# A change to a kernel

A Trainium2 kernel in Tile. Each change is traced through the code before it is run; then its result is given, and at the end why.

## The inputs

From the reference program:

~~~python
D_MODEL = 1024
BATCH = 1
SEQ = 256
DEPTH = 2
CHUNK = 64
N_MIXERS = 2
MIX_WIDTH = D_MODEL // 2
SGU_CHUNK = 128
SGU_HEADS = 4
SGU_HEAD_DIM = MIX_WIDTH // SGU_HEADS
CONV_WIDTH = 3
N_MEM = 256
XA_HEADS = 4
XA_HEAD_DIM = MIX_WIDTH // XA_HEADS
N_EXPERTS = 16
N_GROUPS = 4
GROUP_SIZE = N_EXPERTS // N_GROUPS
TOP_K = 2
D_EXPERT = D_MODEL // 2
N_A = (DEPTH + 1) // 2
N_B = DEPTH // 2
ALPHA = (2 * DEPTH) ** 0.25
BETA = (8 * DEPTH) ** -0.25
LN_EPS = 1e-5
GLA_HEADS = 4
GLA_DK = 64
GLA_DV = 128
GLA_GATE_RANK = 16
GLA_GATE_TEMP = 16.0
GLA_CHUNK = 64
DIFF_HEADS = 4
DIFF_DK = 64
DIFF_DV = 128
N_BUCKETS = 32
MAX_DISTANCE = 128
MLA_HEADS = 16
MLA_Q_LORA = 256
MLA_KV_LORA = 128
MLA_NOPE = 64
MLA_ROPE = 32
MLA_DV = 64
ROPE_THETA = 10000.0
D_FF = 2816
N_EXPERTS_2 = 8
Q_BLOCK = 128
DEEPNORM_ALPHA = (2 * DEPTH) ** 0.25
DEEPNORM_BETA = (8 * DEPTH) ** -0.25
N_EVEN = (DEPTH + 1) // 2
N_ODD = DEPTH // 2
EVEN_IN = sum(EVEN_IN_WIDTHS)
ODD_OUT = MLA_HEADS * MLA_DV
def setup_inputs(seed=0):
    out = dict(first_inputs(seed))
    for name, value in second_inputs(seed + 1).items():
        if name != "x":
            out[name + "_2"] = value
    return out
def setup_inputs(seed=0):
    import zlib
    import numpy as np
    out = dict(_drawn_inputs(seed))
    spreads = {}
    factors = {'sgu_ln_g': 3.819,
     'sgu_b': 3.033,
     'gla_gate_up_2': 2.756,
     'gla_gate_bias_2': 5.897,
     'gla_norm_gain_2': 8.0,
     'diff_norm_gain_2': 8.0,
     'mla_q_norm_gain_2': 8.0,
     'mla_kv_norm_gain_2': 8.0}
    for name, (base, spread) in spreads.items():
        noise = np.random.default_rng([zlib.crc32(name.encode()), seed]).standard_normal(out[name].shape)
        drawn = base * np.exp(spread * noise) if base else spread * noise
        out[name] = jnp.asarray(drawn.astype(out[name].dtype))
    for name, factor in factors.items():
        out[name] = (out[name] * factor).astype(out[name].dtype)
    return out
~~~

## The kernel

This version passes the check below. Parts that the changes do not touch are left out, as marked.

~~~python
from contextlib import ExitStack
import numpy as np
import concourse.bass as bass
import concourse.tile as tile
from concourse import mybir
from concourse._compat import with_exitstack
F32 = mybir.dt.float32
F32R = mybir.dt.float32r
BF = mybir.dt.bfloat16
I32 = mybir.dt.int32
AF = mybir.ActivationFunctionType
OP = mybir.AluOpType
AX = mybir.AxisListType
ET = mybir.EngineType
PSUM = bass.MemoryType.PSUM
DRAM = bass.MemoryType.DRAM
D = 1024
T = 256
ALPHA = 4.0 ** 0.25
E1, F1, CAP1 = 16, 512, 64
E2, F2, CAP2 = 8, 2816, 128
NSL = F2 // 256
N_RAW, N_HL = 12, 6
# ... lines 24 to 32 stand in the diff
    0, 128, 256, 384, 512, 640, 672, 673, 674, 678, 686)
C_N = 687
P_GLA, P_DIFF, P_Q, P_KV, P_CONV, P_LAM, P_N = 0, 1, 2, 4, 5, 17, 21
def half(i, n=128):
    return slice(i * n, i * n + n)
class Stream:
    def __init__(self, k, chunks, ahead=1, limit=None, room=None):
        self.k, self.chunks, self.ahead = k, chunks, ahead
        self.p_raw, self.p_hl, self.small = room or k.p_raw, k.p_hl, room is not None
        self.loaded, self.done, self.pos, self.pool, self.deep = 0, 0, 0, [], 0
        self.raw, self.ready, self.room = [], [], {}
        self.limit = len(chunks) if limit is None else limit
    def load(self, upto, parts=1):
        k = self.k
        while self.loaded < min(upto, len(self.chunks)):
            src, halves, whole = self.chunks[self.loaded]
            if whole == "narrow":
                raw = k.p_c.tile([128, int(1024 * halves)], F32, name="narrow")
            elif whole == "hl":
                raw = self.p_hl.tile([128, int(1024 * halves)], F32, name="whl", tag="whl")
            else:
                raw = self.p_raw.tile([128, int(1024 * halves)], F32, name="raw", tag="raw")
            src = src() if callable(src) else src
            n = int(1024 * halves) // parts
            for i in range(parts):
                k.nc.sync.dma_start(raw[:, half(i, n)], src[:, half(i, n)])
            self.raw.append((raw, halves, whole))
            self.loaded += 1
    def _split(self):
        k, nc = self.k, self.k.nc
        if self.small:
            src, halves, whole = self.chunks[self.done]
        else:
            self.load(self.done + 1)
            raw, halves, whole = self.raw.pop(0)
        room = self.room.pop(self.done, None)
        self.done += 1
        out, raws = [], []
        n = min(1024, int(1024 * halves))
        for h in range(max(1, int(halves))):
            if self.small:
                r = self.p_raw.tile([128, 1024], F32, name="raw", tag="raw")
# ... lines 75 to 77 left out
            raws.append(r)
            if whole:
                out.append((r, None))
                continue
            hl = room[h] if room else self.p_hl.tile([128, 2, 1024], F32R, name="whl", tag="whl")
            hi, lo = hl[:, 0, :n], hl[:, 1, :n]
            nc.scalar.activation(hi, r, AF.Copy)
            on = nc.gpsimd if h >= 2 - (self.pool[self.done - 1] if self.pool else 0) else nc.vector
            on.tensor_tensor(lo, r, hi, op=OP.subtract)
            out.append((hi, lo))
        self.ready.append((out, raws))
# ... lines 89 to 95 stand in the diff
        self.raws = [r[:, half(j, cols)] for r in raws for j in range(r.shape[-1] // cols)]
        for hi, lo in ready:
            for j in range(hi.shape[-1] // cols):
                s = half(j, cols)
                out.append((hi[:, s], lo[:, s] if lo is not None else None))
        return out
    def prepare(self, n):
        while self.done < min(self.pos + n, self.limit):
            self._split()
    def allow(self, limit):
        self.limit = limit
class Banks:
    def __init__(self, k, banks, pool=None, tags=None):
        self.k, self.banks, self.pool, self.tags, self.n = k, banks, pool, tags, 0
    def tile(self, shape, dt, name, tag=None):
        if self.pool is not None and tag not in self.tags:
            return self.pool.tile(shape, dt, name=name, tag=tag)
        self.n += 1
        return self.k.p_ps.tile(shape, dt, name=name, tag=f"b{self.banks[self.n % len(self.banks)]}")
class Begin:
    def __init__(self, k, stream, limit=None):
        self.k, self.stream, self.limit = k, stream, limit
    def allow(self):
        if self.limit is not None:
            self.stream.allow(self.limit)
    def load(self):
        self.allow()
        self.w = [self.stream.get(256, ahead=0)]
    def more(self):
        self.w.append(self.stream.get(256, ahead=0))
    def mul(self, xt, t, which=(0, 1)):
        k = self.k
        if t == 0:
            pool = Banks(k, (2, 3))
            self.ps = [pool.tile([128, 2, 256], F32, name="begin") for i in range(2)]
            for part in range(2):
                for i in which:
                    for b, (wh, wl) in enumerate(self.w[i]):
                        for x, w in (((xt[0], wh), (xt[0], wl)), ((xt[1], wh),))[part]:
                            k.mm(self.ps[i][:, t], x[:, b, half(t)], w, w is wh and part == b == 0, part == 1 and b == 7)
# ... lines 136 to 138 left out
class BeginWhole(Begin):
    def __init__(self, *args, low=False, all=False):
        super().__init__(*args)
        self.low, self.all = low, all
    def last(self, xf):
        if self.low:
            self.low = Banks(self.k, (0, 1)).tile([128, 256], F32, name="low")
# ... lines 146 to 156 left out
    def __init__(self, k, stream, mt, form, dst, limit=None):
# ... lines 158 to 174 left out
class Kern:
    def __init__(self, ctx, tc, a, upto):
        self.ctx, self.tc, self.nc, self.a, self.upto = ctx, tc, tc.nc, a, upto
        nc = self.nc
        def pool(name, bufs, **kw):
            return ctx.enter_context(tc.tile_pool(name=name, bufs=bufs, **kw))
# ... lines 181 to 184 left out
        self.p_xt = pool("xt", 1)
        self.p_s = pool("small", 2)
        self.p_d = pool("dram", 1, space=DRAM)
        self.p_ps = pool("banks", 1, space=PSUM)
# ... lines 189 to 196 left out
        self.ident = c[:, C_ID:C_ID + 128]
# ... lines 198 to 203 left out
        src = a["rb"]
# ... lines 205 to 214 left out
        self.nc.vector.tensor_tensor(lo, src, hi, op=OP.subtract)
    def warm(self, n, src=None):
        src = self.bf if src is None else src
        ps = self.p_ps.tile([128, 256], F32, name="warm", tag="b3")
        for i in range(n):
            self.mm(ps, src[:, 0:128], src, True, True)
    def mm(self, out, lhsT, rhs, start, stop):
        self.nc.tensor.matmul(out, lhsT, rhs, start=start, stop=stop, skip_group_check=True)
    def mm3(self, out, pairs, start=True, stop=True):
        n = len(pairs)
        for i, ((sh, sl), (mh, ml)) in enumerate(pairs):
# ... lines 226 to 231 left out
    def pair(self, out, jobs, start=True, stop=True):
# ... lines 233 to 235 left out
    def quad(self, out, jobs, start=True, stop=True):
# ... lines 237 to 241 left out
        self.nc.scalar.activation(yh, ps, AF.Copy, scale=gate)
        self.nc.vector.scalar_tensor_tensor(yl, ps, gate, yh, op0=OP.mult, op1=OP.subtract)
        return yh, yl
    def rows(self, x, k, s=slice(None)):
        return x[0][:, k, s], None if x[1] is None else x[1][:, k, s]
    def lin_a(self, w, xt, ps, t, order=None):
        self.mm3(ps, [(self.rows(xt, k, half(t)), w[k]) for k in (order or range(len(w)))])
    def lin_b(self, w, xt, ps, nb=2):
# ... lines 250 to 252 left out
    def new_xt(self):
        xh = self.p_xt.tile([128, 8, 256], F32R, name="xh", tag="xh")
        xl = self.p_xt.tile([128, 8, 256], F32R, name="xl", tag="xl")
        return xh, xl
    def xt_room(self, h):
        return self.p_xt.tile([128, 2, 1024], F32R, name=f"room{h}", tag="xh" if h == 0 else "xl")
    def raw_room(self, h):
        return self.p_raw.tile([128, 2, 1024], F32R, name=f"room{h}", tag="raw")
    def load_act(self, src, xt, stream=None):
        raw = self.p_raw.tile([128, 8, 256], F32, name="xraw", tag="raw")
# ... lines 263 to 268 left out
    def load_ln(self, i, gb=None, by=None):
        if gb is None:
            gb = self.p_raw.tile([128, 2, D], F32, name="lngb", tag="raw")
            gb = gb[:, 0], gb[:, 1]
        src = self.a["lnp"]
        for j in range(2):
            (by or self.nc.sync).dma_start(gb[j], bass.AP(tensor=src.tensor, offset=src.offset + (2 * i + j) * D, ap=[[0, 128], [1, D]]))
        return gb
    def newton(self, rs, v, g, y, t):
# ... lines 278 to 280 left out
        one = v.shape[-1] == 1
# ... lines 282 to 300 left out
        for step in self.newton(out, v, g, y, t):
# ... lines 302 to 318 left out
        held = {}
# ... lines 320 to 343 left out
    def out_proj(self, stream, cat, x, pp, ln, room, begin, order=None, free=False):
        nc = self.nc
        gb = None if free else self.load_ln(ln)
        pre = self.p_x.tile([128, 2, D], F32, name="pre", tag="x")
# ... lines 348 to 358 left out
        if free:
            gb = self.load_ln(ln, [self.p_c.tile([128, D], F32, name="lngb", tag=t) for t in ("lng", "lnb")], nc.scalar)
# ... lines 361 to 366 left out
        def norm(t, *more):
            rs, ms[t] = self.ln_rs(st[:, t])
            self.weave(rs, [lambda: None] + [lambda q=q: first(t, q // 2) if q % 2 == 0 else None for q in range(8)], *more)
# ... lines 370 to 384 left out
    def ln_banks(self, pre, src, gb, pp, begin=None, add=None):
# ... lines 386 to 402 left out
        one = lambda t: [lambda: None] + [lambda q=q: first(t, q // 2) if q % 2 == 0 else None for q in range(8)]
# ... lines 404 to 427 left out
        nc.vector.tensor_reduce(nm, src, axis=AX.X, op=OP.max, negate=True)
# ... lines 429 to 440 left out
        ps = pp.tile([128, 2, 256], F32, name="sc", tag="at")
# ... lines 442 to 457 left out
        ps = {}
# ... lines 459 to 481 left out
    def proj(self, stream, xt, pp, form, dst, j, func=AF.Copy):
        ps = pp.tile([128, 2, 256], F32, name="zps", tag="mm")
# ... lines 484 to 507 left out
        src = a["sgu_gb"]
# ... lines 509 to 614 left out
    def logits(self, stream, xt, pool, pp, n, tag, between=None):
        ps = pp.tile([128, 256], F32, name="rps", tag="mm")
        self.narrow(stream, [x.bitcast(F32) for x in xt], ps, 4)
        self.order(False)
        if between is not None:
# ... lines 620 to 622 left out
        ps = pp.tile([128, 2, n], F32, name="rpt", tag="mm")
# ... lines 624 to 642 left out
    def positions(self, pool, pp, mask, n):
# ... lines 644 to 646 left out
        ps = pp.tile([128, 3, n], F32, name="posps", tag="mm")
        st, on = self.bf[:, 0:128], self.bf[:, 128:256]
# ... lines 649 to 653 left out
        pm = pool.tile([128, 2, n], F32, name="pm")
        nc.vector.scalar_tensor_tensor(pm, ps[:, 0:2, :], 1.0, mask, op0=OP.add, op1=OP.mult)
        nc.vector.tensor_scalar(pm, pm, -1.0, None, op0=OP.add)
        cnt = pool.tile([128, n], F32, name="cnt")
        nc.vector.tensor_copy(cnt, ps[:, 2, :])
        return pm, cnt
    def most(self, pool, cnt):
        big = pool.tile([128, 1], F32, name="big")
        self.nc.vector.tensor_reduce(big, cnt, axis=AX.X, op=OP.max)
        bigi = pool.tile([128, 1], I32, name="bigi")
        self.nc.vector.tensor_copy(bigi, big)
        return bigi
    def token_split(self, x):
        h = self.p_xt.tile([128, 2, D], F32R, name="xth", tag="xh")
        lo = self.p_xt.tile([128, 2, D], F32R, name="xtl", tag="xl")
        for q in range(2):
            for t in range(2):
# ... lines 671 to 677 stand in the diff
            for t in range(2):
                if isinstance(e, int):
                    src = m[:, t, e:e + 1].to_broadcast([128, 128])
                else:
                    src = pool.tile([128, 4, 32], F32, name="slsp", tag="slsp", bufs=1)
# ... lines 683 to 689 stand in the diff
        nc.vector.scalar_tensor_tensor(scr, ps[:, 1, :], 1.0, sT.bitcast(F32), op0=OP.mult, op1=OP.mult, accum_out=gs)
        return sT, gs
    def route1(self, pool, pp, ps):
        nc = self.nc
        sh = [128, 2, 4, 4]
        flat = lambda t: t.rearrange("p t g e -> p t (g e)")
        sc = pool.tile(sh, F32, name="sc")
        self.sigmoid = nc.scalar.activation(flat(sc), ps, AF.Sigmoid)
        sel = pool.tile(sh, F32, name="sel")
        nc.vector.tensor_tensor(flat(sel), flat(sc), self.rbb[:, None, :].to_broadcast([128, 2, E1]), op=OP.add)
        m1, o1 = self.first_max(pool, sel, C_DESC4, sh, "a")
        nc.vector.scalar_tensor_tensor(sel, o1, -1e30, sel, op0=OP.mult, op1=OP.add)
        m2, o2 = self.first_max(pool, sel, C_DESC4, sh, "b")
        nc.vector.tensor_tensor(m1, m1, m2, op=OP.add)
        _, og = self.first_max(pool, m1, C_DESC4, [128, 2, 4], "g")
# ... lines 705 to 707 left out
        cb = pool.tile([128, 2, E1], F32, name="cb")
        nc.vector.tensor_tensor(cb, flat(sc), mask, op=OP.mult)
        s = pool.tile([128, 2], F32, name="gsum")
        nc.vector.tensor_reduce(s, cb, axis=AX.X, op=OP.add)
        nc.vector.reciprocal(s, s)
        nc.vector.tensor_tensor(cb, cb, s[:, :, None].to_broadcast([128, 2, E1]), op=OP.mult)
        pm, cnt = self.positions(pool, pp, mask, E1)
        return cb, pm, cnt
    def turned_hidden(self, h, hh, hl, g, u, pg, tag, after=None):
        nc = self.nc
        with ExitStack() as st:
            if after is not None:
                st.enter_context(self.tc.issue_after(after.ins))
            nc.scalar.activation(h, g, AF.Silu)
        nc.vector.tensor_tensor(h, h, u, op=OP.mult)
        ps = pg.tile([128, 2, 256], F32, name="tb", tag=tag)
        for j in range(2):
            for t in range(2):
                nc.tensor.transpose(ps[:, j, half(t)], h[:, t, half(j)], self.ident)
        self.split(hh, hl, ps)
    def dense1(self, stream, xt, wt, e, halves, acc, pool, pg, py, began=None):
        nc = self.nc
        whole = xt[1] is None
        for f in halves:
# ... lines 732 to 734 left out
            if began is not None:
                began.mul(xt, 1, (1,))
                self.turned_hidden(h, hh, hl, *began.ps, pg, "rg", self.sigmoid)
            else:
                g = []
                for i in range(2):
                    ps = pg.tile([128, 2, 256], F32, name="rg", tag="rg")
                    self.lin_b(stream.get(256), xt, ps)
# ... lines 743 to 756 left out
    def moe1(self, layer, stream, x, xt, fill, began, begin):
        nc, tc = self.nc, self.tc
        pre = self.p_x.tile([128, 2, D], F32, name="pre", tag="x")
        part = lambda e: e == 0 and fill is None
        with ExitStack() as st:
            pool = st.enter_context(tc.tile_pool(name=f"moe{layer}", bufs=1))
            with ExitStack() as st2:
# ... lines 764 to 767 left out
                cb, pm, cnt = self.route1(pool, pp, lg)
# ... lines 769 to 774 left out
                else:
                    dp = st2.enter_context(tc.tile_pool(name=f"d{layer}", bufs=1))
                    pg = st2.enter_context(tc.tile_pool(name=f"dg{layer}", bufs=4, space=PSUM))
# ... lines 778 to 782 left out
            bank = lambda t, c: ya[t][c]
            with ExitStack() as st2:
                w2 = st2.enter_context(tc.tile_pool(name=f"moew{layer}", bufs=2))
                pg, pp = Banks(self, (0, 1)), Banks(self, (2, 3))
                xe, slots, hs, ys = {}, {}, {}, {}
                lo, up = half(0, 64), half(1, 64)
                def gather(es):
                    n = 4
                    S = w2.tile([128, 2, 4, CAP1], F32R, name="S", tag="S", bufs=1)
                    for t in range(2):
                        nc.vector.tensor_tensor(S[:, t, :n], self.iota[:, None, :CAP1].to_broadcast([128, n, CAP1]),
                                                pm[:, t, es[0]:es[0] + n, None].to_broadcast([128, n, CAP1]), op=OP.is_equal)
                    xs = w2.tile([128, 8, 4, CAP1], F32, name="xe", tag="xe", bufs=1)
                    for i, e in enumerate(es):
                        xe[e] = xs[:, :, i]
                    for k in range(8):
                        ps = pp.tile([128, 4, CAP1], F32, name="gps", tag="mm")
                        for i, src in enumerate((xth, xtl)):
                            for t in range(2):
                                self.mm(ps[:, :n], src[:, t, half(k)], S[:, t, :n], i == t == 0, i == t == 1)
                        if k % 2:
                            nc.vector.tensor_copy(xs[:, k, :n], ps[:, :n])
                        else:
                            nc.scalar.activation(xs[:, k, :n], ps[:, :n], AF.Copy)
# ... lines 807 to 822 left out
                def hidden(e, h):
# ... lines 824 to 832 left out
                def down(e):
# ... lines 834 to 839 left out
                    ys[e] = self.slot_out([self.p_c.tile([128, 512], F32R, name="sy", tag=t) for t in ("lng", "lnb")], ps, slots[e][1])
                def scatter(e):
                    for t in range(2):
                        for c in range(2):
                            if e == 0:
                                self.mm(ya[t][c], self.ident, pre[:, t, half(c, 512)], True, False)
                        for i in range(2):
                            for c in range(2):
                                r = half(c, 64)
                                self.mm(ya[t][c], slots[e][0][r, half(t)], ys[e][i][r, :], False, e == E1 - 1 and i == 1)
                    del slots[e], ys[e]
                for e in range(E1 + 1):
# ... lines 852 to 861 left out
                    if e == E1:
                        begin.load()
                        gb = self.load_ln(2 * layer + 1)
# ... lines 865 to 869 left out
    def turned(self, x, pg, tag, whole=False):
# ... lines 871 to 883 left out
        self.nc.vector.tensor_scalar(w, pm, float(cap), None, op0=OP.is_ge)
        self.nc.vector.tensor_tensor(w, w, cb, op=OP.mult)
        return w
    def rest1(self, layer, bank, x, cb, pm, bigi, part):
        nc, tc = self.nc, self.tc
        rv = nc.values_load(bigi[0:1, 0:1], engines=BRANCH, min_val=0, max_val=T)
        with tc.If(rv > CAP1):
            with ExitStack() as st:
                p1 = st.enter_context(tc.tile_pool(name=f"rest{layer}", bufs=1))
                pg, py = Banks(self, (0, 1)), Banks(self, (2, 3))
                room = st.enter_context(tc.tile_pool(name=f"rr{layer}", bufs=2))
# ... lines 895 to 915 left out
        ps = pp.tile([128, 512], F32, name="bps", tag="mm")
        nc.tensor.matmul(ps, rb, self.oh, start=True, stop=True)
# ... lines 918 to 931 left out
    def spread(self, ps, rs, i):
        for t in range(2):
            self.nc.tensor.transpose(ps[:, half(t)], rs[:, i, t:t + 1].to_broadcast([128, 128]), self.ident)
    def even(self, stream, x, xt, began, begin, pool, pp):
# ... lines 936 to 950 left out
        two = [self.p_raw.tile([128, 2, 1024], F32, name=f"room{i}", tag="raw") for i in range(2)]
# ... lines 952 to 968 left out
        def gates():
            ps, tmp = [], [w(), w()]
            for d in range(2):
                ps.append(pp.tile([128, 2, 256], F32, name="glps", tag="at"))
# ... lines 973 to 1010 left out
        def states(b):
            kv = {}
            ps = [pp.tile([128, 3, 128], F32, name="kvps", tag="at") for par in range(2)]
            jobs = [[(d, ck) for d in range(2) for ck in orders[d] if ck % 2 == par] for par in range(2)]
# ... lines 1015 to 1030 left out
        at = {}
        def gla_attn(b):
# ... lines 1033 to 1038 left out
            for h in range(2):
                at[2 * b + h] = pool.tile([128, 2, 2, 128], F32, name="attn", tag="w", bufs=self.nw)
                nc.vector.tensor_tensor(at[2 * b + h], ps[h], msk[:, :, None, :].to_broadcast([128, 2, 2, 128]), op=OP.mult)
        def gla_out(b):
            ps = [pp.tile([128, 256], F32, name="ogps", tag="at") for h in range(2)]
            for t in range(2):
# ... lines 1045 to 1047 left out
                jobs = [(d, ck, ck - 1 if d == 0 else 2 - ck) for d in range(2) for ck in (2 * t, 2 * t + 1)]
                jobs = [j for j in jobs if j[2] >= 0]
# ... lines 1050 to 1146 left out
    def gate_up(self, stream, xt, pool, pg, began=None):
# ... lines 1148 to 1151 left out
            h = pool.tile([128, 2, 256], F32, name="fh", tag="fh")
# ... lines 1153 to 1158 left out
            ps = pg.tile([128, 2, 256], F32, name="fgu", tag="fgu")
# ... lines 1160 to 1163 left out
        h = pool.tile([128, 2, 256], F32, name="fh", tag="fh")
        hh = pool.tile([128, 2, 256], F32R, name="fhh", tag="fhh")
        hl = pool.tile([128, 2, 256], F32R, name="fhl", tag="fhl")
# ... lines 1167 to 1176 left out
    def swiglu(self, stream, xt, pool, pg, ya, began=None, n=NSL):
# ... lines 1178 to 1184 left out
    def four(self, pool):
        return [[pool.tile([128, 512], F32, name=f"fy{t}{h}") for h in range(2)] for t in range(2)]
    def ffn(self, stream, x, xt, began, begin, ln):
        nc, tc = self.nc, self.tc
        pre = self.p_x.tile([128, 2, D], F32, name="pre", tag="x")
        with ExitStack() as st:
            pool = st.enter_context(tc.tile_pool(name="ffn", bufs=2))
            py = st.enter_context(tc.tile_pool(name="ffny", bufs=1, space=PSUM))
# ... lines 1193 to 1195 left out
            gb = self.load_ln(ln)
# ... lines 1197 to 1200 left out
    def odd(self, stream, x, xt, began, begin, pool, pp):
# ... lines 1202 to 1204 left out
        hl = pool.tile([128, 2, 3, 256], F32R, name="room0")
# ... lines 1206 to 1214 left out
        def norm(dst, src, n):
            sums = self.p_s.tile([128, 2], F32, name="rmss")
            sq = pool.tile([128, 2, 256], F32, name="sq", tag="w", bufs=self.nw)
            for t in range(2):
                nc.scalar.activation(sq[:, t, :n], src[:, t], AF.Square, accum_out=sums[:, t:t + 1])
            rs = self.p_s.tile([128, 2], F32, name="rmr2")
            self.rsqrt(rs, sums, 1.0 / n, 1e-6)
            for t in range(2):
                nc.scalar.activation(dst[:, t], src[:, t], AF.Copy, scale=rs[:, t:t + 1])
# ... lines 1224 to 1236 left out
        ps = turn(krt)
# ... lines 1238 to 1299 left out
        return self.out_proj(stream, catT, x, pp, 6, room, begin, free=True)
    def route2(self, pool, w2, pp, ps):
# ... lines 1302 to 1310 left out
        pm, cnt = self.positions(pool, pp, both, E2)
# ... lines 1312 to 1315 left out
        gt = w2.tile(sq, F32, name="gt", tag="sel", bufs=1)
# ... lines 1317 to 1322 left out
        idx = pool.tile([128, n], F32, name="idx")
        nc.vector.tensor_reduce(idx, gt, axis=AX.X, op=OP.add)
        idxi = pool.tile([128, n], I32, name="idxi")
        nc.vector.tensor_copy(idxi, idx)
# ... lines 1327 to 1334 left out
        cb = pool.tile(sh, F32, name="cb")
        nc.vector.tensor_tensor(cb, o1, w1.to_broadcast(sh), op=OP.mult)
        nc.vector.tensor_tensor(lg, o2, ex.to_broadcast(sh), op=OP.mult)
        nc.vector.tensor_tensor(cb, cb, lg, op=OP.add)
        out = [cb, pm]
        sh = [128, 2, n, n]
        tmp = w2.tile(sh, F32, name="permt", tag="sT", bufs=1)
        for name, src, less in (("pms", pm, float(CAP2)), ("cbs", cb, 0.0)):
# ... lines 1343 to 1347 left out
            out.append(o)
        full = pool.tile([128, E2], F32, name="cap")
        nc.vector.memset(full[:, 0:1], float(CAP2 + CAP3))
        cap = full[:, 1:]
        nc.vector.tensor_scalar(cap, rank, float(HEAVY) - 0.5, float(CAP2 - CAP1), op0=OP.is_lt, op1=OP.mult)
        mid = pool.tile([128, n], F32, name="mid")
        nc.vector.tensor_scalar(mid, rank, float(SMALL) - 0.5, float(CAP1 - CAP3), op0=OP.is_lt, op1=OP.mult)
        nc.vector.scalar_tensor_tensor(cap, mid, float(CAP3), cap, op0=OP.add, op1=OP.add)
        over = pool.tile([128, E2], F32, name="over")
        nc.vector.tensor_tensor(over, cnt, full, op=OP.subtract)
        nc.vector.tensor_scalar(over, over, 0.0, None, op0=OP.max)
        return (*out, full, self.most(pool, over))
    def index2(self, r):
        idx, regs = self.ranked
        if r not in regs:
# ... lines 1363 to 1376 stand in the diff
            out += [("up", *j)] if j else []
            out += [("down", *turned)] if turned else []
            turned = None
            if last is not None:
                if isinstance(last[0], int):
                    turned = last
                out.append(("hid" if turned else "down", *last))
            out += [("more", *j)] if j else []
            last = j
        return out
    def chunks2(self, jobs):
        w = self.a["w_moe2"]
        def chunk(r, j):
            if r is None or r == FIRST:
# ... lines 1391 to 1393 left out
            return (lambda: w[bass.ds(self.index2(r), 1), j].rearrange("o p f -> (o p) f")), 2, r >= HEAVY
        c = []
        for step, r, s in self.steps2(jobs):
            if step == "up":
                c += [chunk(r, 2 * s), chunk(r, 2 * s + 1)]
            elif step == "down":
                c.append(chunk(r, 2 * NSL + s))
        return c
    def moe2(self, stream, x, xt, began, ln, out):
        nc, tc = self.nc, self.tc
        pre = self.p_x.tile([128, 2, D], F32, name="pre", tag="x")
        with ExitStack() as st:
            pool = st.enter_context(tc.tile_pool(name="m2", bufs=1))
            w2 = st.enter_context(tc.tile_pool(name="m2w", bufs=2))
            p0 = st.enter_context(tc.tile_pool(name="m2y0", bufs=1, space=PSUM))
            pg, early = Banks(self, (0, 1)), Banks(self, (0, 1))
            lg = self.logits(stream, xt, w2, early, E2, "fh")
            cb, pm, pms, cbs, cap, over = self.route2(pool, w2, early, lg)
            for t in range(2):
                nc.gpsimd.tensor_scalar(pre[:, t], x[:, t], ALPHA, None, op0=OP.mult)
            y0 = self.four(p0)
# ... lines 1415 to 1422 stand in the diff
                    return self.gate_up(stream, xt, w2, pg, began if s == 0 else None)
                ps = pg.tile([128, 2, 256], F32, name="sgu", tag="fgu")
                h = w2.tile([128, 2, 256], F32, name="sh", tag="fh")
                h, t = h[:, 0], h[:, 1, 0:128]
                if r < HEAVY:
                    raws = []
                    for i in range(2):
                        w = stream.get(256)
                        raws.append(stream.raws)
                        self.mm3(ps[:, i, :], [((xe[r][:, k, 0], xe[r][:, k, 1]), w[k]) for k in range(8)])
# ... lines 1433 to 1439 stand in the diff
                        return h, t
                    return h
                ps = ps[:, 0]
                w = enumerate(zip(stream.get(256), stream.get(256)))
                if r < SMALL:
                    self.pair(ps, [(xe[r][:, k], g[0], u[0]) for k, (g, u) in w])
                else:
                    ps, h = ps[:, 0:128], h[:, 0:128]
                    self.quad(ps, [(xe[r][:, k], *(v[0][:, half(j)] for v in (g, u) for j in range(2))) for k, (g, u) in w])
                nc.scalar.activation(h[hi], ps[lo], AF.Silu)
                nc.vector.tensor_tensor(h[hi], h[hi], ps[hi], op=OP.mult)
                return h
            def hid(r, s, h):
                if r < HEAVY:
                    ps = pg.tile([128, 320], F32, name="shT", tag="fgu")
                    tail = None
                    if r == FIRST:
                        h, t = h
                        tail = w2.tile([128, 2, CAP3], F32, name="thT", tag="thT")
                        nc.tensor.transpose(ps[:, 256:], t[hi], self.ident[hi, hi])
                        nc.scalar.activation(tail.rearrange("p j n -> p (j n)"), ps[:, 256:], AF.Copy)
                    for j in range(2):
                        nc.tensor.transpose(ps[:, half(j)], h[:, half(j)], self.ident)
                    ps = ps[:, 0:256].rearrange("p (j n) -> p j n", j=2)
                    hh = w2.tile([128, 2, 128], F32R, name="shh", tag="fhh")
                    hl = w2.tile([128, 2, 128], F32R, name="shl", tag="fhl")
# ... lines 1466 to 1468 left out
                ps = pg.tile([128, 2, n], F32, name="lT", tag="fgu")
                if r < SMALL:
                    for j in range(2):
                        nc.tensor.transpose(ps[:, j, :], h[hi, half(j)], self.ident[hi, hi])
                else:
                    nc.tensor.transpose(ps.rearrange("p j n -> p (j n)"), h[hi], self.ident[hi, hi])
                hT = w2.tile([128, 2, n], F32, name="lhT", tag="fhh")
                nc.scalar.activation(hT, ps, AF.Copy)
                return hT
            def down(r, s, h):
                w = stream.get(1024)
                if r is None:
                    self.dense_down(w, h, y0, s == 0, s == DENSE2 - 1)
                    if s == DENSE2 - 1:
                        for t in range(2):
                            for c in range(2):
                                v = pre[:, t, half(c, 512)]
                                nc.vector.scalar_tensor_tensor(v, y0[t][c], cb[:, t, 0:1], v, op0=OP.mult, op1=OP.add)
                    return
                start, stop = s == (DENSE2 if r == FIRST else 0), s == NSL - 1
# ... lines 1489 to 1499 stand in the diff
                cs = [half(c, 512) for c in range(2)]
                if r < HEAVY:
                    for c in range(2):
                        self.mm3(ys[r][c], [((h[0][:, k, :], h[1][:, k, :]), (w[k][0][:, cs[c]], w[k][1][:, cs[c]])) for k in range(2)],
                                 start=start, stop=stop)
                    if r == FIRST:
                        x = h[2]
                        quarters(ys[TAIL][:, 0:256])
                elif r < SMALL:
                    self.pair(ys[r][0], [(h[:, k], w[k][0][:, cs[0]], w[k][0][:, cs[1]]) for k in range(2)], start, stop)
                else:
                    quarters(ys[r][0][:, 0:256])
                if not stop:
                    return
# ... lines 1514 to 1530 stand in the diff
            def select(r):
                n = size(r)
                if r in small:
                    m = len(small) + 1
                    sel[r] = w2.tile([128, 2, m, n], F32, name="sel", tag="sel", bufs=1)
                    for t in range(2):
                        nc.vector.tensor_tensor(sel[r][:, t], self.iota[:, None, :n].to_broadcast([128, m, n]),
                                                pms[:, t, SMALL + 1:, None].to_broadcast([128, m, n]), op=OP.is_equal)
                    sel[r] = sel[r].rearrange("p t m n -> p t (m n)")
                    t = w2.tile([128, 8, m * n], F32, name="xq", tag="xq", bufs=1)
                    for e in (*small, TAIL):
                        xe[e] = t[:, :, half(e - SMALL, n)]
                    xe["small"] = t
                    return
# ... lines 1545 to 1556 stand in the diff
                for k in range(m):
                    for t in range(2):
                        self.mm(ps[:, k], x[:, t, half(m * q + k)], sel[r][:, t], t == 0, t == 1)
                v = xe["small" if r in small else r][:, half(q, m)]
                if r < HEAVY:
                    self.split(v[:, :, 0], v[:, :, 1], ps)
                else:
                    nc.scalar.activation(v, ps, AF.Copy)
# ... lines 1565 to 1571 stand in the diff
            def scatter(r, t, c):
                ps = pg.tile([128, 512], F32, name="scps", tag="fgu")
                for i in range(2):
# ... lines 1575 to 1634 stand in the diff
    def rest2(self, pre, bank, x, cb, pm, cap, over, p1):
        nc, tc = self.nc, self.tc
        rv = nc.values_load(over[0:1, 0:1], engines=BRANCH, min_val=0, max_val=T)
        with tc.If(rv > 0):
            wt = p1.tile([128, 2, E2], F32, name="left", bufs=1)
            for t in range(2):
                nc.vector.tensor_tensor(wt[:, t], pm[:, t], cap, op=OP.is_ge)
                nc.vector.tensor_tensor(wt[:, t], wt[:, t], cb[:, t], op=OP.mult)
                for c in range(2):
                    nc.scalar.activation(pre[:, t, half(c, 512)], bank[t][c], AF.Copy)
            pg = Banks(self, (0, 1, 2, 3))
            xt = self.turned(x, pg, "fgu")
            for e in range(E2):
                todo = range(0 if e else DENSE2, NSL)
                self.swiglu(Stream(self, self.chunks2([(lambda e=e: e, s) for s in todo])), xt, p1, pg, bank, n=len(todo))
                for t in range(2):
                    for c in range(2):
                        v = pre[:, t, half(c, 512)]
                        nc.vector.scalar_tensor_tensor(v, bank[t][c], wt[:, t, e:e + 1], v, op0=OP.mult, op1=OP.add)
            for t in range(2):
                for c in range(2):
                    nc.scalar.activation(bank[t][c], pre[:, t, half(c, 512)], AF.Copy)
    def ln_out(self, pre, bank, gb, out):
        nc = self.nc
        self.order(True)
# ... lines 1660 to 1662 left out
        for t in range(2):
            for c in range(2):
                nc.vector.bn_stats(st[:, t, c, :], bank[t][c])
            a, b = self.ln_rs(st[:, t])
            steps.append(a)
            ms.append(b)
        piece = lambda t, c: pre[:, t, half(c, 512)]
        def centre():
            nc.vector.tensor_scalar(nm, ms[1][0], -1.0, None, op0=OP.mult)
            for c in range(2):
                v = piece(1, c)
                nc.scalar.activation(v, bank[1][c], AF.Identity, bias=nm)
                nc.gpsimd.tensor_tensor(v, v, gb[0][:, half(c, 512)], op=OP.mult)
        def first(c):
            nc.vector.scalar_tensor_tensor(piece(0, c), bank[0][c], ms[0][0], gb[0][:, half(c, 512)], op0=OP.subtract, op1=OP.mult)
        none = lambda: None
        self.weave(steps[1][:1] + [centre] + steps[1][1:], steps[0], [none, none, none, lambda: first(0), none, none, lambda: first(1)])
        for t, c in ((0, 0), (1, 1), (0, 1), (1, 0)):
            v, b = piece(t, c), gb[1][:, half(c, 512)]
# ... lines 1682 to 1689 left out
    def run(self, out):
        nc, tc, a = self.nc, self.tc, self.a
        wd, wh = a["w_dense"], a["w_half"]
        pos = [0, 0]
        narrow = [[(a["w_narrow"][i], 0.25, "narrow")] for i in range(4)]
        def full(n, whole=False):
            pos[0] += n
            return [(wd[i], 2, whole) for i in range(pos[0] - n, pos[0])]
        def small():
            pos[1] += 1
            return [(wh[pos[1] - 1], 1, False)]
# ... lines 1701 to 1708 left out
        def spread(c):
            turn = ["raw"] * N_RAW + ["hl"] * N_HL
            n = len(turn)
            return [(src, halves, turn[i % n] if i < len(c) - N_HL else "raw") for i, (src, halves, whole) in enumerate(c)]
        chunks = full(16) + narrow[0] + full(2) + spread(pipe1(0, False))
# ... lines 1714 to 1754 left out
            mt = tuple(self.p_raw.tile([128, 8, 256], F32R, name=nm, tag="raw") for nm in ("memh", "meml"))
# ... lines 1756 to 1805 left out
    same = j // 64 == i // 64
# ... lines 1807 to 1864 left out
    half = []
# ... lines 1866 to 1911 left out
~~~

## The check

Each version is built for the chip and then run in the instruction-level simulator with its race detector on. The run must end, and the outputs must be finite and agree with the reference within bounds. A version can fail by a data race, a semaphore race, a deadlock, NaN or inf, wrong values, a read of memory that it has not written, or a refusal by the build. The simulator fills memory that was never written with NaN and refuses most reads of bytes that still belong to an earlier tile. Tile gives a tile its slot at its first write; tiles of one tag take their slots in the order in which the code first writes them, while other ready work may be reordered; a deadlock over slots is found when the kernel is built.

## Change 1, to the kernel above

~~~diff
--- before.py
+++ after.py
@@ -24,9 +24,8 @@
 WARM0, WARM = 30, 24
 POOL = tuple(map(int, "0021001000012221112220221210"))
 LAG = 2
-DENSE2, HEAVY, SMALL, CAP3 = 3, 3, 4, 32
+DENSE2, HEAVY, SMALL, CAP3 = 2, 3, 4, 32
 FIRST, TAIL = -1, 7
-SEQ2, AMONG2 = (4, 0, 5, 1, 6, 2, 3), (3, 0, 3, 0, 2, 0, 0)
 RSQ = (1024 / 27) ** 2
 BRANCH = [ET.PE, ET.DVE, ET.Activation, ET.SP]
 C_ID, C_FT, C_BT, C_IOTA, C_ONES, C_SUM4, C_CIDX, C_PIDX, C_DESC4, C_DESC8, C_QIDX = (
@@ -89,7 +88,7 @@
     def get(self, cols, ahead=None):
         self.pos += 1
         self.prepare(self.ahead if ahead is None else ahead)
-        while sum(not c[2] for c in self.chunks[self.pos:self.done]) < self.deep and self.done < min(self.pos + 6, self.limit):
+        while sum(not c[2] for c in self.chunks[self.pos:self.done]) < self.deep and self.done < min(self.pos + 4, self.limit):
             self._split()
         out = []
         ready, raws = self.ready.pop(0)
@@ -671,7 +670,7 @@
                 s = half(q, 512)
                 self.split(h[:, t, s], lo[:, t, s], x[:, t, s])
         return h, lo
-    def slot_rows(self, pool, pp, pm, cb, e, idx, tag="mm", scr="h", bufs=2):
+    def slot_rows(self, pool, pp, pm, cb, e, idx, tag="mm", scr="h", bufs=2, sT=None):
         nc = self.nc
         ps = pp.tile([128, 2, 256], F32, name="slps", tag=tag)
         for i, m in enumerate((pm, cb)):
@@ -683,7 +682,8 @@
                     nc.vector.tensor_copy(src, m[:, t, e, None].to_broadcast([128, 4, 32]))
                     src = src.rearrange("p a b -> p (a b)")
                 nc.tensor.transpose(ps[:, i, half(t)], src, self.ident)
-        sT = pool.tile([128, 256], F32R, name="sT", tag="sT", bufs=bufs)
+        if sT is None:
+            sT = pool.tile([128, 256], F32R, name="sT", tag="sT", bufs=bufs)
         nc.vector.tensor_scalar(sT, ps[:, 0, :], idx, None, op0=OP.is_equal)
         scr = pool.tile([128, 256], F32, name="slscr", tag=scr, bufs=2)
         gs = pool.tile([128, 1], F32, name="gs", tag="gs")
@@ -1363,14 +1363,12 @@
             regs[r] = self.nc.values_load(idx[0:1, r:r + 1], engines=[ET.SP], min_val=1, max_val=E2 - 1)
         return regs[r]
     def jobs2(self):
-        out = [(None, s) for s in range(DENSE2)]
-        for r, n in zip(SEQ2, AMONG2):
-            at = [(2 * i + 1) * NSL // (2 * n) for i in range(n)]
-            for s in range(NSL):
-                for _ in range(at.count(s)):
-                    out.append((FIRST, DENSE2 + sum(d == FIRST for d, _ in out)))
-                out.append((r, s))
-        return out
+        one = lambda r, i=0, n=NSL: [(r, s) for s in range(i, n)]
+        def turns(a, b):
+            return [j for i in range(max(len(a), len(b))) for j in a[i:i + 1] + b[i:i + 1]]
+        z, h, l = one(FIRST, DENSE2), one(2), one(3)
+        return (one(None, 0, DENSE2) + z[:2] + turns(one(4), z[2:]) + turns(one(0), one(5)) + turns(one(1), one(6))
+                + h[:3] + turns(h[3:], l[:8]) + l[8:])
     def steps2(self, jobs):
         out, turned, last = [], None, None
         for j in [*jobs, None, None]:
@@ -1415,8 +1413,9 @@
             xe, sel, slots, ys, sums = {}, {}, {}, {}, {}
             size = lambda r: CAP2 if r < HEAVY else CAP1 if r < SMALL else CAP3
             small = range(SMALL, E2 - 1)
-            last = SEQ2[-1]
-            before, after = dict(zip(SEQ2[1:], SEQ2)), dict(zip(SEQ2, SEQ2[1:]))
+            jobs = self.jobs2()
+            last = jobs[-1][0]
+            begins, ends = {r: i for i, (r, _) in reversed([*enumerate(jobs)])}, {r: i for i, (r, _) in enumerate(jobs)}
             lo, hi = half(0, 64), half(1, 64)
             def up(r, s):
                 if r is None:
@@ -1433,7 +1432,7 @@
                     nc.scalar.activation(h, ps[:, 0, :], AF.Silu)
                     nc.vector.tensor_tensor(h, h, ps[:, 1, :], op=OP.mult)
                     if r == FIRST:
-                        ps = p0.tile([128, 128], F32, name="tgu", tag="fy11")
+                        ps = self.p_ps.tile([128, 128], F32, name="tgu", tag="b3")
                         self.quad(ps, [(xe[TAIL][:, k], *(v[:, half(j)] for v in w for j in range(2))) for k, w in enumerate(zip(*raws))])
                         nc.scalar.activation(t[hi], ps[lo], AF.Silu)
                         nc.vector.tensor_tensor(t[hi], t[hi], ps[hi], op=OP.mult)
@@ -1489,11 +1488,15 @@
                 if start and r == FIRST:
                     ys[r] = [p0.tile([128, 512], F32, name=f"zy{c}", tag=f"fy0{c}") for c in range(2)]
                     ys[TAIL] = p0.tile([128, 512], F32, name="ty", tag="fy10")
+                elif start and r < HEAVY or start and r == small[0]:
+                    ys[r] = [self.p_ps.tile([128, 512], F32, name=f"sy{c}", tag=f"b{2 + c}") for c in range(2 if r < HEAVY else 1)]
                 elif start:
-                    ys[r] = [self.p_ps.tile([128, 512], F32, name=f"sy{c}", tag=f"b{2 + c}") for c in range(2 if r < HEAVY else 1)]
+                    ys[r] = [p0.tile([128, 512], F32, name="sy", tag="fy11")]
                 def quarters(y):
                     self.quad(y, [(x[:, k], *(stream.raws[k][:, half(j, 256)] for j in range(4))) for k in range(2)], start, stop)
                 def collect(q, y):
+                    if "small" not in ys:
+                        ys["small"] = w2.tile([128, 1024], F32, name="yq", bufs=1)
                     for j in range(4):
                         nc.scalar.activation(ys["small"][half(q, 32), half(j, 256)], y[half(j, 32)], AF.Copy)
                 x = h
@@ -1514,17 +1517,9 @@
                 if r == FIRST:
                     collect(3, ys[TAIL][:, 0:256])
                 if r in small:
-                    if r == small[0]:
-                        ys["small"] = w2.tile([128, 1024], F32, name="yq", bufs=1)
                     collect(r - SMALL, ys[r][0][:, 0:256])
-                    if r != small[-1]:
-                        return
-                    r = "small"
-                    src = [ys[r][:, half(c, 512)] for c in range(2)]
                 else:
-                    src = ys[r]
-                if r != FIRST:
-                    gated(r, src)
+                    gated(r, ys[r])
             def gated(r, src):
                 room = [self.p_c.tile([128, 2, 512], F32R, name="sy", tag=t) for t in ("lng", "lnb")]
                 ys[r] = [self.slot_out([y[:, c] for y in room], v, slots[r][1]) for c, v in enumerate(src)]
@@ -1545,12 +1540,14 @@
                 sel[r] = w2.tile([128, 2, n], F32, name="sel", tag="sel", bufs=1)
                 for t in range(2):
                     nc.vector.tensor_scalar(sel[r][:, t], self.iota[:, :n], pms[:, t, r + 1:r + 2], None, op0=OP.is_equal)
-                if r == FIRST:
+                if r in (FIRST, 1):
                     xe[r] = w2.tile([128, 8, 2, CAP2], F32R, name="xe", tag="xe", bufs=1)
                 elif r < HEAVY:
                     xe[r] = self.p_xt.tile([128, 8, 2, CAP2], F32R, name="xe", tag="xh")
                 else:
-                    xe[r] = w2.tile([128, 8, CAP1], F32, name="xl", tag="xq", bufs=1)
+                    v = self.p_xt.tile([128, 3, 512], F32, name="xl", tag="xl")
+                    xe[r] = v[:, 0].rearrange("p (k m) -> p k m", k=8)
+                    rooms.append(v[:, 1, 0:256].bitcast(F32R))
             def gather(r, q):
                 n, m = sel[r].shape[-1], 4 if r < HEAVY or r in small else 8
                 ps = pg.tile([128, m, n], F32, name="gps", tag="fgu")
@@ -1565,7 +1562,7 @@
             def rows(r):
                 idx = C_PIDX if r == "small" or r < HEAVY else C_CIDX
                 e, idx = (slice(SMALL + 1, TAIL + 2), C_QIDX) if r == "small" else (r + 1, idx)
-                slots[r] = self.slot_rows(w2, pg, pms, cbs, e, self.c[:, idx:idx + 1], "fgu", "fh", 1)
+                slots[r] = self.slot_rows(w2, pg, pms, cbs, e, self.c[:, idx:idx + 1], "fgu", "fh", 1, rooms[0] if r == last else None)
             def spread(r, i, t, c, ps, start):
                 rows, y = (slice(0, 128), ys[r][c]) if r == "small" or r < HEAVY else (half(c, 64), ys[r][0])
                 self.mm(ps, slots[r][0][rows, half(t)], y[i][rows, :], start, i == 1)
@@ -1575,60 +1572,63 @@
                     spread(r, i, t, c, ps, i == 0)
                 v = pre[:, t, half(c, 512)]
                 nc.vector.tensor_tensor(v, v, ps, op=OP.add)
-            def more(r, s):
-                b = before.get(r)
-                b = "small" if b == small[-1] else None if b in small else b
-                if b is not None and 2 <= s < 6:
-                    scatter(b, (s - 2) // 2, (s - 2) % 2)
-                n = after.get(r)
-                if n is not None and n not in small:
-                    if s == 5:
-                        select(n)
-                    if s in (7, 8) and (n < HEAVY or s == 7):
-                        gather(n, s - 7)
-                if r is None and s > 0:
-                    r = (FIRST, small[0])[s - 1]
-                    select(r)
-                    for q in range(2):
-                        gather(r, q)
-                    return
-                if r == after[small[-1]]:
-                    if s == 6:
-                        rows(FIRST)
-                        gated(FIRST, ys[FIRST])
-                    if s in (8, 9):
-                        for c in range(2):
-                            scatter(FIRST, s - 8, c)
-                    if s == NSL - 1:
-                        rows(r)
-                elif s == 6 and r not in (None, FIRST, *small[:-1]):
-                    rows("small" if r in small else r)
-                if r == last and s == 8:
-                    bank.extend(self.four(p0))
+            gb, bank, hidden, rooms, work = [], [[None, None], [None, None]], {}, [], {}
+            def at(i, fn, *args):
+                work.setdefault(i, []).append((fn, args))
+            def norm():
+                v = w2.tile([128, 2, D], F32, name="lngb", tag="xe", bufs=1)
+                gb.extend(self.load_ln(ln, (v[:, 0], v[:, 1]), nc.scalar))
+            def total(t, c, tile):
+                bank[t][c] = tile()
+                self.mm(bank[t][c], self.ident, pre[:, t, half(c, 512)], True, False)
+            def shared():
+                ps = pg.tile([128, 512], F32, name="fy11")
+                pg.banks = (pg.banks[(pg.n + 1) % 2],)
+                return ps
+            def spreads(r):
+                for i in range(2):
                     for t in range(2):
                         for c in range(2):
-                            self.mm(bank[t][c], self.ident, pre[:, t, half(c, 512)], True, False)
-            gb, bank, hidden = [], [], {}
-            for step, r, s in self.steps2(self.jobs2()):
+                            spread(r, i, t, c, bank[t][c], False)
+            halves = [(t, c) for t in range(2) for c in range(2)]
+            for r, i in ((FIRST, DENSE2 - 1), (small[0], DENSE2 - 1), *((r, begins[r] - 3) for r in range(SMALL))):
+                at(i - (0 <= r < SMALL), select, r)
+                for q in range(1 if HEAVY <= r < SMALL else 2):
+                    at(i + q * (0 <= r < SMALL), gather, r, q)
+            for r in (FIRST, 0, 1):
+                at(ends[r] - 1, rows, r)
+                for q in range(4):
+                    at(ends[r] + 3 + q, scatter, r, *halves[q])
+            i = ends[1] + 7
+            at(i, rows, "small")
+            at(i, lambda: gated("small", [ys["small"][:, half(c, 512)] for c in range(2)]))
+            for q in range(4):
+                at(i + 1 + q, scatter, "small", *halves[q])
+            assert i + 5 < ends[2] < ends[last] - 2
+            at(ends[2] - 1, rows, 2)
+            at(ends[last] - 4, rows, last)
+            at(ends[last] - 9, norm)
+            for (t, c), tag in zip(halves, ("fy00", "fy01", "fy10")):
+                at(ends[2] + 1, total, t, c, lambda tag=tag: p0.tile([128, 512], F32, name=tag, tag=tag))
+            at(ends[last], total, 1, 1, shared)
+            at(ends[last], spreads, 2)
+            done = 0
+            for step, r, s in self.steps2(jobs):
                 if step == "up":
-                    if r == SEQ2[0] and s == 0:
+                    if done == DENSE2:
                         fixed = tc.manual_schedule(engines={ET.PE, ET.DVE, ET.Activation})
                         fixed.__enter__()
                         stream.deep = 2
-                    if r == last and s == 2:
-                        v = w2.tile([128, 2, D], F32, name="lngb", tag="xe", bufs=1)
-                        gb = self.load_ln(ln, (v[:, 0], v[:, 1]), nc.scalar)
                     hidden[r, s] = up(r, s)
                 elif step == "hid":
                     hidden[r, s] = hid(r, s, hidden[r, s])
                 elif step == "down":
                     down(r, s, hidden.pop((r, s)))
                 else:
-                    more(r, s)
-            for i in range(2):
-                for t in range(2):
-                    for c in range(2):
-                        spread(last, i, t, c, bank[t][c], False)
+                    for fn, args in work.get(done, ()):
+                        fn(*args)
+                    done += 1
+            spreads(last)
             fixed.__exit__(None, None, None)
             self.rest2(pre, bank, x, cb, pm, cap, over, w2)
             self.ln_out(pre, bank, gb, out)
~~~

### Trace

1. Diff, in order.
 - `DENSE2` goes from 3 to 2; `SEQ2` and `AMONG2` go.
 - `get`: lookahead bound 6 becomes 4.
 - `slot_rows`: optional `sT` tile from the caller.
 - `jobs2`: new interleaved order. `moe2`: `begins` and `ends` tables.
 - `up`: "tgu" moves from `fy11` to PSUM tag `b3`.
 - `down`: 4 and heavy ranks on `b2`/`b3`; ranks 3, 5, 6 on `fy11`; "yq" made in `collect`; `gated` called directly.
 - `select`: rank 1 on tag "xe", rank 3 on tag "xl" with a spare part pushed to `rooms`.
 - `more` is replaced by a `work` table; the last sum tile, `bank[1][1]`, comes from `shared()`, which takes a bank from `pg`.

2. Job indices. z has FIRST s=2..10, nine jobs. Indices 0,1 dense; 2,3 FIRST; 4..21 rank 4 with FIRST (FIRST ends at 17, rank 4 at 21); 22..43 ranks 0/5; 44..65 ranks 1/6; 66..68 rank 2; 69..84 ranks 2/3; 85..87 rank 3. Ends: FIRST 17, 4 21, 0 42, 5 43, 1 64, 6 65, 2 83, 3 87. Each rank covers every slab; FIRST begins at `DENSE2`, matching `start = s == (DENSE2 if r == FIRST else 0)`, and `rest2` also counts from `DENSE2`.

3. Step order. `steps2` gives per trip: up j, down j-2, hid j-1, more j. A dense job goes down one trip later. So `done == DENSE2` holds at exactly one "up", job 2, and `fixed` is entered once before its exit. Two None trips flush down 86, hid 87 and down 87 after the work at 87. No job is dropped.

4. Work table. select FIRST and 4 at 1; rank 0: select 18, gathers 19, 20 before its up at 22; rank 1: 40, 41, 42 before 44; rank 2: 62, 63, 64 before 66; rank 3: 66, 67 before 70. rows: FIRST 16, 0 at 41, 1 at 63, small 71, 2 at 82, 3 at 83. gated runs in down at end+2: FIRST 19, 0 at 44, 1 at 66, 2 at 85, 3 in the last trip; each follows its rows. Scatters: 20..23, 45..48, 67..70, small 72..75. The assertion reads 76 < 83 < 85, which holds.

5. Is "yq" fully written before the small sum reads it? Quarter 3 comes from TAIL in trip 19, quarter 0 in trip 23, quarter 1 in 45, quarter 2 in 67; the read is at 71. All 128 rows are written, and the first `collect` creates the tile.

6. Do the SBUF tags turn over safely? "sT" has one buffer: rows(0) at 41 follows scatter FIRST at 23, rows(1) at 63 follows 48, small at 71 follows 70, rows(2) at 82 follows 75. Rank 3 would collide with rank 2, which lives until 87, but it takes `rooms[0]`, pushed at 66. That piece is 256 words of `v[:, 1]`, while `v[:, 0]` holds 8 × 64 = 512 words; they are disjoint. Tags "lng"/"lnb": rank 2's y is read by `spreads` at 87, ahead of gated(3) in the final trip. Tag "xe": FIRST's last up is 17, rank 1's gather is at 41, `norm` at 78 follows the last rank 1 up at 64. Tag "xh": rank 0's last up is 42, rank 2's gather 63. These close.

7. PSUM during the loop. "tgu" on `b3` is last used in up 17; rank 4 holds only `b2` until trip 23; rank 0 takes `b2`, `b3` from trip 24 and releases them at 44; rank 1 begins down at 46 and ends at 66; rank 2 begins at 68. `fy11`: dense y0, then 5 (25 to 45), 6 (47 to 67), 3 (72 onward). `fy00`, `fy01`, `fy10` held FIRST until 19, and `total` retakes them at 84. The order is acyclic.

8. `shared()`. At trip 87 `pg.tile` increments `n` and returns a tile on tag `b0` or `b1`, then `pg.banks` becomes the other one. Remaining `pg` use, hid 87, therefore goes to the other bank. `spreads(last)` adds to `bank[1][1]`. Inside the loop this is consistent: the sum's bank is no longer handed out by this `pg`.

9. Does anything outside this `pg` object still hand out that bank while the sum lives? After the loop comes `self.rest2(pre, bank, x, cb, pm, cap, over, w2)`. It is unchanged and contains `pg = Banks(self, (0, 1, 2, 3))`, a fresh object that knows nothing of the reservation. Its `tile` returns `self.k.p_ps.tile(..., tag=f"b{...}")`, and the pool is `self.p_ps = pool("banks", 1, space=PSUM)`: one slot per tag. Successive calls give b1, b2, b3, b0, b1 and so on.

10. How long does `bank[1][1]` live? In `rest2` it is first copied into `pre`, then passed as the accumulator to `self.swiglu(..., xt, p1, pg, bank, n=len(todo))`, read by `scalar_tensor_tensor(v, bank[t][c], ...)` for each of eight experts, and written back by `activation(bank[t][c], pre...)`. Afterwards `ln_out` reads it in `bn_stats(st[:, t, c, :], bank[t][c])`. So the tile is accessed after every `pg` tile of `rest2`.

11. Do `rest2`'s tiles reach both `b0` and `b1`? `turned`'s body is left out, but `gate_up` prints `ps = pg.tile([128, 2, 256], F32, name="fgu", tag="fgu")`, and it receives this `pg` through `swiglu` for 9 slabs of expert 0 and 11 of each other expert. With four-way rotation both tags are asked for repeatedly. Whichever parity `shared()` chose, a new tile on that tag must have its first write inside the If.

12. The cycle. The new tile gets the only slot of the tag when the old one is released, and the release waits on all accessors of `bank[1][1]`. Those accessors include the down products of the same slab, which need the hidden values computed from the new tile, and the later `ln_out` reads. The new tile waits for the old, and the old waits for work behind the new. Before the change all four sums came from `four(p0)` on `fy00` to `fy11`, separate from `b0`..`b3`, so this wait did not exist. The branch is traced at build whatever `rv > 0` turns out to be, so input values do not avoid it.

13. Remaining places. The `get` bound of 4 only reduces lookahead; the rest of `Stream` that fixes its slots is partly left out. The F32R bitcast operand of `rows(3)` is written by VectorE into SBUF, which is legal. Nothing else printed points to an earlier failure.

14. Weighing. Schedule, tags and slots in the loop close; the one fault is the sum tile parked in `b0`/`b1` while `rest2` rotates over all four single-slot banks. It is certain on any schedule and should surface when slots are assigned at build, as a slot deadlock. The forecast is a deadlock.

Verdict before the run: it deadlocks (chance of passing: 6 in 100).

### Result

The version deadlocked.

~~~text
DeadlockException: Deadlock detected!
Tile rT_22758 (needed by I-22759, InstMatmult from kernel.py::876) is waiting for a slot of tag 'b0' of pool 'banks' (bufs=1); all of that tag's slots are held by fy11_22676.
Tile whl_22897 (needed by I-22898, InstActivation from kernel.py::83) is waiting for a slot of tag 'whl' (without tag= or offset=, a tile's tag is its name) of pool 'hl' (bufs=6); all of that tag's slots are held by whl_22768, whl_22771, whl_22776, whl_22779, whl_22833, whl_22836.
Tile raw_23507 (needed by I-23508, InstDMACopy from kernel.py::57) is waiting for a slot of tag 'raw' (without tag= or offset=, a tile's tag is its name) of pool 'raw' (bufs=12); all of that tag's slots are held by raw_22895, raw_22952, raw_23015, raw_23048, raw_23105, raw_23168, raw_23201, raw_23258, raw_23321, raw_23354, raw_23411, raw_23474.
If the tiles on a line above must be live at the same time, raise bufs= for their tag or give some of them another tag.
  line 1908, in kernel: with tile.TileContext(nc) as tc:
~~~

## Trying a fix

Steps 8 to 12 found it. `fy11_22676` is the sum tile from `shared()`, in the only slot of tag `b0`; `rT_22758` is asked for inside `rest2`. `rest2` can leave both `b0` and `b1`, whichever of them `shared()` took; `b2` and `b3` are free by then.

~~~diff
--- before.py
+++ after.py
@@ -1643,5 +1643,5 @@
                 for c in range(2):
                     nc.scalar.activation(pre[:, t, half(c, 512)], bank[t][c], AF.Copy)
-            pg = Banks(self, (0, 1, 2, 3))
+            pg = Banks(self, (2, 3))
             xt = self.turned(x, pg, "fgu")
             for e in range(E2):
~~~

Rank 2's sums leave `b2` and `b3` in trip 85, before `rest2`, and nothing in `rest2` then asks for the bank of `bank[1][1]`. The `whl` and `raw` lines should be followers of the first wait. The risk is that `turned` or `gate_up` needs more than two live tiles; the `pg` of the dense jobs and that of `rest1` already rotate over two banks. A fault in values hidden behind the deadlock remains possible. Chance of passing: 85 in 100.

The patched version was refused by the build.

~~~text
DOES NOT COMPILE: [INTERNAL_ERROR] [NCC_INLA001] Unhandled exception with message: === BIR verification failed ===
Reason: Instruction output is consumed by FP32r matmult I-22703 but is not rounded to FP32r
Instruction: I-21314
Opcode: Activation
Instruction Source: (Activation: I-21314)Source Kernel "kernel:"File "kernel.py",line 1561
Output index: 0
Argument AP:
Access Pattern: [[1536,128],[1,512]]
Offset: 0
Memory Location: {xl_21207}@SB<0,185824>(128x6144)#Internal DebugInfo: <xl_21207||[128, 3, 512]>
[cut]
~~~

### A second try, on top of the first

The slot deadlock is gone; the build now reaches a refusal that it hid. FP32r matmult I-22703 is reported to consume output 0 of Activation I-21314, not rounded to FP32r, in `xl_21207`, `[128, 3, 512]`; the stack is cut. `select(3)` makes that tile F32. `gather` writes `v[:, 0]`, 512 words, through `nc.scalar.activation(v, ps, AF.Copy)`, and `v[:, 1, 0:256].bitcast(F32R)` becomes rank 3's `sT`, which `spread` multiplies. The words are disjoint, so the verifier appears to judge the whole memory location. Step 13 passed the bitcast. The repair needs a separate F32R tile that leaves rank 2's `sT` alone. Tag `xh` serves: rank 2's `xe` has its last `up` in trip 83, before `rows(3)` in that trip's work, and `xh` already holds larger tiles.

~~~diff
--- before.py
+++ after.py
@@ -1546,7 +1546,5 @@
                     xe[r] = self.p_xt.tile([128, 8, 2, CAP2], F32R, name="xe", tag="xh")
                 else:
-                    v = self.p_xt.tile([128, 3, 512], F32, name="xl", tag="xl")
-                    xe[r] = v[:, 0].rearrange("p (k m) -> p k m", k=8)
-                    rooms.append(v[:, 1, 0:256].bitcast(F32R))
+                    xe[r] = self.p_xt.tile([128, 8, CAP1], F32, name="xl", tag="xl")
             def gather(r, q):
                 n, m = sel[r].shape[-1], 4 if r < HEAVY or r in small else 8
@@ -1563,5 +1561,6 @@
                 idx = C_PIDX if r == "small" or r < HEAVY else C_CIDX
                 e, idx = (slice(SMALL + 1, TAIL + 2), C_QIDX) if r == "small" else (r + 1, idx)
-                slots[r] = self.slot_rows(w2, pg, pms, cbs, e, self.c[:, idx:idx + 1], "fgu", "fh", 1, rooms[0] if r == last else None)
+                sT = self.p_xt.tile([128, 256], F32R, name="sTl", tag="xh") if r == last else None
+                slots[r] = self.slot_rows(w2, pg, pms, cbs, e, self.c[:, idx:idx + 1], "fgu", "fh", 1, sT)
             def spread(r, i, t, c, ps, start):
                 rows, y = (slice(0, 128), ys[r][c]) if r == "small" or r < HEAVY else (half(c, 64), ys[r][0])
@@ -1573,5 +1572,5 @@
                 v = pre[:, t, half(c, 512)]
                 nc.vector.tensor_tensor(v, v, ps, op=OP.add)
-            gb, bank, hidden, rooms, work = [], [[None, None], [None, None]], {}, [], {}
+            gb, bank, hidden, work = [], [[None, None], [None, None]], {}, {}
             def at(i, fn, *args):
                 work.setdefault(i, []).append((fn, args))
~~~

Rank 3's F32 rows and its F32R `sT` become separate memory locations, and every printed write to the new tile is F32R. Its slot on `xh` opens after up 83, which precedes `rows(3)` in the code, and closes after `spreads(last)`, before `rest2`. No SBUF is added. The remaining risk is a fault that simulation first shows, such as wrong values or a race in the new order, since neither earlier build reached it. Chance of passing: 82 in 100.

The patched version passed the check.

The second run passes. The first showed the slot deadlock gone, the second that rank 3's separate F32R `sT` clears the refusal; the patched version was not run on a chip. Both faults are cured for the check. `rest2` gives up two banks of its rotation, one of them free, and the spare part of `xl` goes unused; reserving only the bank that `shared()` took was another place. That `turned`, `gate_up` and `swiglu` get by on two banks rests on lines that are left out; the passing build bears it out.

## Why change 1 failed

Two rules decide the case. The first is the message's: a tile waits while all slots of its tag are held, and every later user of the tag counts, whatever object hands it out. `shared()` narrowed only its own `pg.banks`. In the starting kernel `bank.extend(self.four(p0))` kept all four sums in `p0`, outside `banks`, so the four-bank rotation in `rest2` was harmless.

The second is the build's, hidden behind the first: an instruction output that an FP32r matmult consumes has to be rounded to FP32r. The refusal names an Activation that wrote other words of the same tile, so the verifier appears to apply the rule to the whole memory location, not to the words read. A `bitcast` of a spare part does not make a separate location. Before the change, `sT` was an F32R tile of its own on tag "sT", and rank 3's tile "xl", on tag "xq", held only F32 data.

On a chip. The build stops while the instructions are being ordered, so no program exists and nothing reaches a chip.

The trace in hindsight. Steps 9 to 12 decided the first result and hold: the fresh `Banks` object in `rest2` ignores the reservation made by `shared()`. The recounted job ends 17, 21, 42, 43, 64, 65, 83, 87 agree with the code, as do 9 slabs for expert 0 and 11 for the others.

Step 13 is false where it calls the bitcast operand of `rows(3)` legal. It looked at the VectorE write of those words and not at the F32 writes of `gather` to the same tile. Step 6 had found the two ranges disjoint, which is true but did not satisfy the build. So step 14 is false too in naming one fault only.

The runs settle two open points. Step 8 left `b0` or `b1` undecided; it is `b0`. Step 11 rested on `gate_up`; the first stall is already at a tile `rT`, most likely in the left-out `turned`, so the products named in step 12 are not needed for that stall, though the later uses of `bank` are. The pass of the patched version bears out the loop order of steps 2 to 7 for the check, apart from the place of rank 3's `sT` in step 6, which the patch moved to a tile of its own.

To carry over. When a change moves a long-lived accumulator into a rotating set of single-slot PSUM tags, check every later object that rotates over the same tags, including one built in an unchanged callee or inside an If, against the accumulator's last access. When it carves an F32R matmul operand out of a larger tile by `bitcast`, check every write to that whole tile, not only the writes to the carved words.
